# A change to a kernel

A Trainium2 kernel in raw Bass. Each change is traced through the code before it is run; then its result is given, and at the end why.

## The inputs

From the reference program:

~~~python
D_MODEL = 2048
BATCH = 1
SEQ = 256
DEPTH = 1
DEC_BATCH = 8
DEC_SEQ = 4
PAST_LEN = 256
PAGE_SIZE = 128
N_HEADS = 16
HEAD_DIM = 64
D_ATTN = N_HEADS * HEAD_DIM
D_CONV = 1024
CONV_W = 3
D_FF = ((8 * D_MODEL // 3 + 255) // 256) * 256
Q_BLOCK = 128
RMS_EPS = 1e-6
ATTN_SCALE = HEAD_DIM ** -0.5
FORGET_BIAS_INIT = 4.0
IN_SIZES = (D_ATTN, D_ATTN, D_ATTN, N_HEADS, D_CONV, D_CONV, D_CONV, D_MODEL, D_MODEL)
N_IN = sum(IN_SIZES)
kernel_name = "fox_shortconv_gated_hybrid_step"
_drawn_inputs = setup_inputs
def setup_inputs(seed: int = 0) -> dict:
    key = jax.random.key(seed)
    ks = jax.random.split(key, 24)
    n_pages = PAST_LEN // PAGE_SIZE
    n_pool = (DEC_BATCH * n_pages * 5) // 4
    nrm = lambda k, shape, s=1.0: jax.random.normal(k, shape, jnp.float32) * s
    page_table = jax.random.permutation(ks[0], n_pool)[:DEC_BATCH * n_pages]
    page_table = page_table.reshape(DEC_BATCH, n_pages).astype(jnp.int32)
    return {
        "x_prompt": nrm(ks[1], (BATCH, SEQ, D_MODEL)),
        "x_sample": nrm(ks[2], (DEC_BATCH, DEC_SEQ, D_MODEL)),
        "cache_k": nrm(ks[3], (DEPTH, n_pool, PAGE_SIZE, N_HEADS, HEAD_DIM)),
        "cache_v": nrm(ks[4], (DEPTH, n_pool, PAGE_SIZE, N_HEADS, HEAD_DIM)),
        "cache_logf": jax.nn.log_sigmoid(FORGET_BIAS_INIT + nrm(ks[5], (DEPTH, n_pool, PAGE_SIZE, N_HEADS), 0.5)),
        "state_conv": nrm(ks[6], (DEPTH, DEC_BATCH, CONV_W - 1, D_CONV)),
        "page_table": page_table,
        "c_prompt": nrm(ks[7], (BATCH, D_MODEL)),
        "c_sample": nrm(ks[8], (DEC_BATCH, D_MODEL)),
        "w_ada": nrm(ks[9], (DEPTH, D_MODEL, 6 * D_MODEL), 0.5 * D_MODEL ** -0.5),
        "b_ada": nrm(ks[10], (DEPTH, 6 * D_MODEL), 0.02),
        "g_pre1": 1.0 + nrm(ks[11], (DEPTH, D_MODEL), 0.02),
        "w_in": nrm(ks[12], (DEPTH, D_MODEL, N_IN), D_MODEL ** -0.5),
        "b_f": FORGET_BIAS_INIT + nrm(ks[13], (DEPTH, N_HEADS), 0.5),
        "w_conv": nrm(ks[14], (DEPTH, CONV_W, D_CONV), CONV_W ** -0.5),
        "w_oa": nrm(ks[15], (DEPTH, D_ATTN, D_MODEL), D_ATTN ** -0.5),
        "w_ob": nrm(ks[16], (DEPTH, D_CONV, D_MODEL), D_CONV ** -0.5),
        "w_o": nrm(ks[17], (DEPTH, D_MODEL, D_MODEL), D_MODEL ** -0.5),
        "g_post1": 1.0 + nrm(ks[18], (DEPTH, D_MODEL), 0.02),
        "g_pre2": 1.0 + nrm(ks[19], (DEPTH, D_MODEL), 0.02),
        "w_ffn_in": nrm(ks[20], (DEPTH, D_MODEL, 2 * D_FF), D_MODEL ** -0.5),
        "w_ffn_out": nrm(ks[21], (DEPTH, D_FF, D_MODEL), D_FF ** -0.5),
        "g_post2": 1.0 + nrm(ks[22], (DEPTH, D_MODEL), 0.02),
    }
def setup_inputs(seed=0):
    import zlib
    import numpy as np
    out = dict(_drawn_inputs(seed))
    spreads = {}
    factors = {'cache_logf': 8.0, 'g_post1': 8.0, 'g_pre2': 23.221, 'g_post2': 33.091}
    for name, (base, spread) in spreads.items():
        noise = np.random.default_rng([zlib.crc32(name.encode()), seed]).standard_normal(out[name].shape)
        drawn = base * np.exp(spread * noise) if base else spread * noise
        out[name] = __import__('jax').numpy.asarray(drawn.astype(out[name].dtype))
    for name, factor in factors.items():
        out[name] = (out[name] * factor).astype(out[name].dtype)
    return out
~~~

## The kernel

This version passes the check below. Parts that the changes do not touch are left out, as marked.

~~~python
from contextlib import ExitStack, contextmanager
import numpy as np
import concourse.bass as bass
import concourse.mybir as mybir
from concourse.alu_op_type import AluOpType as ALU
F32 = mybir.dt.float32
F32R = mybir.dt.float32r
I32 = mybir.dt.int32
ACT = mybir.ActivationFunctionType
AX = mybir.AxisListType
P = 128
EPS = 1e-6
MASKED = -1e30
RAW = 4
SPLIT = 2
SK = 4
SN = 512
MT = SN // P
NMOD = 6
class Own:
    def __init__(self, eng, sem):
        self.eng, self.sem, self.n, self.turn = eng, sem, 0, 0
    def mark(self, ins):
        ins.then_inc(self.sem, 1)
        self.n += 1
# ... lines 26 to 28 left out
    def wait(self, n=None):
        self.eng.wait_ge(self.sem, (self.n if n is None else n) + self.turn)
# ... lines 31 to 39 left out
def layer(nc, x_prompt, x_sample, cache_k, cache_v, cache_logf, state_conv, page_table, c_prompt,
          c_sample, w_ada, vectors, w_in, w_f, b_f, w_oa, w_ob, w_o, w_ffn_in, w_ffn_out, y_prompt, y_sample, k_prompt, v_prompt, logf_prompt,
          conv_prompt, k_sample, v_sample, logf_sample, conv_sample):
    _, TP, D = x_prompt.shape
    SB, ST, _ = x_sample.shape
    TS = SB * ST
    NT = TP + TS
    _, POOL, PAGE, H, DH = cache_k.shape
# ... lines 48 to 52 left out
    KT = D // P
# ... lines 54 to 56 left out
    NC = 1 + SB
    SCALE = DH ** -0.5
    PAST = NPG * PAGE
# ... lines 60 to 64 left out
    PER_HALF = 3 * KT // SK
# ... lines 66 to 72 left out
    MIXES = D // SN
    PER_MIX = 2 * (KT // SK) + 2 * (KA // SK)
    N_O = N_MIX + MIXES * PER_MIX
    PER_O = KT // SK
    N_F1 = N_O + MIXES * PER_O
# ... lines 78 to 98 left out
    SPARE = 2
# ... lines 100 to 105 left out
    ADA_MAIN = A_QKV + len(ADA_AT)
    O_ADA = 3
    ADA_T = ADA_MAIN + O_ADA
# ... lines 109 to 111 left out
    PIECE = 2
# ... lines 113 to 125 left out
    with ctx:
        def sem(name):
            return ctx.enter_context(nc.semaphore(name))
        base = -(-nc.sbuf_base // 64) * 64
        at = [base]
        def place(name, shape, dt=F32, where=None):
            size = 4 * int(np.prod(shape[1:]))
            if where is None:
                where = at[0]
                at[0] += -(-size // 32) * 32
            assert where % 32 == 0, name
            return nc.alloc_sbuf_tensor_at(name, shape, dt, offset=where)
# ... lines 138 to 146 left out
        modG = place("modG", [P, KT, NC])
# ... lines 148 to 174 left out
        off_act = at[0]
# ... lines 176 to 223 left out
        after = place("after", [P, P], where=R + 3 * DA * 4 + TP * 4)
# ... lines 225 to 244 left out
        assert w <= off_split + 2 * SPLIT * SK * SN * 4, w - off_split
# ... lines 246 to 248 left out
        assert w <= top
        y_hi = place("y_hi", [P, KC, NT], F32R, where=o_qkv)
        y_lo = place("y_lo", [P, KC, NT], F32R, where=o_qkv + B_ACT8)
        m_T = place("m_T", [P, KT, NT], where=o_qkv + 2 * B_ACT8)
# ... lines 253 to 260 stand in the diff
        rstd1 = place("rstd1", [P, NT], where=o_sel)
        roots = place("roots", [P, 12], where=o_sel + NT * 4)
        diag2 = place("diag2", [P, 3, P], where=tail)
        base_x = place("base_x", [P, NT], where=o_qkv + 2 * B_ACT8 + 2 * SK * SN * 4)
        assert o_qkv + 2 * B_ACT8 + 2 * SK * SN * 4 + NT * 4 <= tail
        x1A = place("x1A", [P, KT, NT], where=off_act + KT * NT * 4)
# ... lines 267 to 273 stand in the diff
        f_T = place("f_T", [P, KT, NT], where=R + KF * NT * 4)
        assert KF * NT * 4 + KT * NT * 4 <= tail - R
        sg = place("sg", [P, MT, NT], where=tail)
        y_rows = place("y_rows", [P, 3, D], where=R)
        bank = [ctx.enter_context(nc.psum_tensor(f"bank{b}", [P, 512], F32)) for b in range(8)]
# ... lines 279 to 285 left out
        ada_t_full = [sem(f"ada_t_full{s}") for s in range(RAW)]
        s_out, s_kout = sem("out_done"), sem("kout_done")
        raw_turn, mm_turn, ada_turn, bank_turn = (sem(n) for n in (
            "raw_turn", "mm_turn", "ada_turn", "bank_turn"))
# ... lines 290 to 293 left out
        s_st, st_ps, x_ps = sem("state_in"), sem("st_ps"), sem("x_ps")
        x_dve, shift_in, hi_first, lo_first = (sem(n) for n in ("x_dve", "shift_in", "hi_first", "lo_first"))
        ada_copied, ada_T, ada_mods, ada_turned = (sem(n) for n in (
            "ada_copied", "ada_T", "ada_mods", "ada_turned"))
# ... lines 298 to 303 stand in the diff
            "diag2_done", "base_ps", "cross_done", "r_done", "c_done", "cq_ps"))
        strips_ps, strips_out = sem("strips_ps"), sem("strips_out")
        hi_half, lo_half = sem("hi_half"), sem("lo_half")
        sumsq_done, diag_done, diag_ps = sem("sumsq_done"), sem("diag_done"), sem("diag_ps")
# ... lines 308 to 329 left out
        own_act, own_dve, own_pool, own_sp = sem("own_act"), sem("own_dve"), sem("own_pool"), sem("own_sp")
# ... lines 331 to 353 left out
        def copy_row(eng, copy, n):
            dst = row_tile(n)
            eng.wait_ge(rowT_ps, n + 1)
            copy(dst, bank[ROW_BANK[n]][0:dst.shape[0], :]).then_inc((rowT_a, rowT_d)[n % 2], 1)
# ... lines 358 to 370 left out
        def _(sp):
            def load_ada(m, s, src, ring=ada):
                sp.wait_ge(ada_turn, m + 1)
# ... lines 374 to 377 left out
            def load_first(v):
                if v < 2 * SPARE:
                    src = w_ada[(1 - v % 2) * MIXES].rearrange("q p a n -> (q p a n)").rearrange(
                        "(h q p a n) -> h q p a n", h=2, q=SK, p=P, a=SK)
                    for q in range(SK):
                        if v >= SPARE:
                            sp.wait_ge(ada_turn, SK * (v - 1) + q + 1)
# ... lines 385 to 464 left out
            def load_pages(s, kv):
# ... lines 466 to 474 left out
                for pg, r in enumerate(pages):
# ... lines 476 to 495 left out
            def load_group(ga, ring):
                for q in range(SK):
                    load_ada(SK * ga + q, q, slot(w_ada, ga - SPARE, q), ring)
            with sp.Fori(0, O_ADA) as i:
                load_o(i)
                sp.wait_ge(mm_turn, MT * (SPLIT + N_O))
                sp.wait_ge(m_done, MIXES + 1)
                load_group(ADA_MAIN + i, ada_o)
            load_o(O_ADA)
            load_group(ADA_T, ada_o)
            def load_t(q):
                sp.dma_start(ada_t[q][:, :, :],
                             slot(w_ada, ADA_T + 1 - SPARE, q)).then_inc(ada_t_full[q], 16)
            sp.wait_ge(act_hi, H_HI + 2 + 4)
            sp.wait_ge(act_lo, 6 + 4)
            for q in range(2):
                load_t(q)
# ... lines 513 to 525 stand in the diff
            load_f1(0, None, True)
            load_f1(1, ADA_F)
            with sp.Fori(1 + F_ADA, F1S) as i:
                load_f1(i)
# ... lines 530 to 540 left out
        def _(pe):
            def product(n, first, last, G, kt0, hi, lo, buf, between=None, inside=None, tiles=SK, banks=0, half=None):
                if half is None:
# ... lines 544 to 546 left out
                for mt in range(MT):
                    if mt == MT // 2 and half is not None:
                        pe.wait_ge(raw_turn, RAW + n + 1)
                    if mt == 2 and between is not None:
                        ada_transpose(between)
                    if inside is not None:
                        inside(mt)
                    if first and G is not None:
                        pe.wait_ge(bank_turn, BT + MT * G + mt + 1)
                    cols = slice(mt * P, mt * P + P)
                    for a in range(tiles):
# ... lines 558 to 560 left out
                        mm = pe.matmul(acc, w_lo[buf][:, a, cols], hi[:, kt, :], start=False,
                                       stop=last and a == tiles - 1)
                    mm.then_inc(mm_turn, 1)
            def ada_slot(q, use, src, full=ada_full):
                pe.wait_ge(full[q], 16 * use)
# ... lines 566 to 568 left out
                mm.then_inc(ada_turn, 1)
            def ada_rows(v, ring=ada, full=ada_full, use=1, first=True, last=True, parts=range(SK)):
                for q in parts:
                    k = SK * v + q
                    pe.wait_ge(full[q], 16 * use)
                    for a in range(SK):
                        mm = pe.matmul(bank[4][32 * a:32 * a + 32, :], cT[:, k, :], ring[q][:, a, :], start=first and q == 0,
                                       stop=last and q == SK - 1, tile_position=(0, 32 * a))
                    mm.then_inc(ada_turn, 1)
# ... lines 578 to 583 left out
            pe.sem_inc(mm_turn, MT * SPLIT)
            pe.sem_inc(ada_turn, RAW)
# ... lines 586 to 663 left out
            def first_product():
# ... lines 665 to 667 left out
                for mt in range(MT):
                    pe.wait_ge(bank_turn, BT + MT * G_UCB + mt + 1)
# ... lines 670 to 676 left out
                for mt in range(MT):
# ... lines 678 to 680 left out
                    pe.matmul(acc, w_lo[0][:, 1, cols], a_hi[:, 1, :], start=False, stop=True).then_inc(mm_turn, 1)
# ... lines 682 to 805 left out
            def first_rows(mt):
# ... lines 807 to 812 left out
                if mt == 3:
                    pe.wait_ge(bank_turn, BT + MT * (G_QKV + 4))
                    turn_rows(6)
                    turn_rows(7)
            for u in range(QKV):
# ... lines 818 to 828 left out
                if u == 19:
# ... lines 830 to 832 left out
                    pe.wait_ge(bank_turn, BT + MT * (G_QKV + 3))
# ... lines 834 to 837 left out
                if u == 21:
                    pe.wait_ge(sufT_done, 1)
                    pe.wait_ge(bank_turn, BT + MT * (G_QKV + 6))
# ... lines 841 to 930 left out
            pe.wait_ge(bank_turn, BT + MT * G_MIX + 2)
# ... lines 932 to 936 left out
            pe.wait_ge(bank_turn, BT + MT * (G_MIX + 1))
# ... lines 938 to 971 left out
            def mix_products(i, first=False):
                for t in range(PER_MIX):
                    n = N_MIX + PER_MIX * i + t
                    g = G_MIX + 4 * i
                    if t < 4:
                        if first and t == 0:
                            pe.wait_ge(S_max, 2 * SB)
                        product(n, t == 0, t == 3, g, SK * t, a_hi, a_lo, t % SPLIT, None,
                                last_sample if first and t == 0 else None)
                    elif t < 6:
                        if first and t == 4:
                            pe.wait_ge(sO_lo, SB)
                        product(n, t == 4, t == 5, g + 1, SK * (t - 4), o_hi, o_lo, t % SPLIT)
                    elif t < 10:
                        product(n, t == 6, t == 9, g + 2, SK * (t - 6), a_hi, a_lo, t % SPLIT)
                    else:
                        if first and t == 10:
                            pe.wait_ge(act_lo, 4 + 2)
                        product(n, t == 10, t == 11, g + 3, SK * (t - 10), y_hi, y_lo, t % SPLIT)
# ... lines 991 to 997 left out
            def o_products(i):
                for t in range(PER_O):
                    pe.wait_ge(act_lo, 6 + t + 1)
                    product(N_O + PER_O * i + t, t == 0, t == 3, G_O + i, SK * t, a_hi, a_lo, t % SPLIT)
                    if t == 2 and i < O_ADA:
                        pe.wait_ge(ada_turned, i + 1 + len(ADA_AT))
                        ada_rows(i + 1, ada_o, use=i + ADA_MAIN + 1 - SPARE)
            for i in range(O_ADA + 1):
                o_products(i)
            def sum_partitions(rows, last):
                pe.wait_ge(sqr_done, rows)
                pe.matmul(bank[7][:, 0:NT], ones[:, 0:P], sqr[:, :], start=True, stop=False)
                pe.wait_ge(sq_done, last - 1)
                pe.matmul(bank[7][:, 0:NT], ones[:, 0:P], sq4[:, MT - 2, :], start=False, stop=False)
                pe.wait_ge(sq_done, last)
                pe.matmul(bank[7][:, 0:NT], ones[:, 0:P], sq4[:, MT - 1, :], start=False, stop=True).then_inc(ms_ps, 1)
            sum_partitions(MT + LAST - 1, Q_O + KT)
            evicted = BT + MT * (G_O + O_ADA + 1)
# ... lines 1016 to 1024 stand in the diff
                mm.then_inc(strips_ps, 1)
            pe.wait_ge(ada_turned, ADA_T - A_B1)
            ada_rows(0, ada_o, use=ADA_T + 1 - SPARE, last=False, parts=(0,))
# ... lines 1028 to 1035 stand in the diff
                        pe.wait_ge(ada_turned, ADA_T + 1 - A_B1)
                pe.wait_ge(raw_turn, RAW + N_F1 + 1)
                for h in range(2):
                    if h == 0:
                        pe.wait_ge(h2_hi, 1)
                        pe.wait_ge(h2_s, 1)
                        for mt in range(MT):
                            pe.wait_ge(bank_turn, BT + MT * G_F1 + mt + 1)
# ... lines 1044 to 1051 left out
                    else:
                        ada_rows(2, ada_o, use=ADA_T + 2 - SPARE, first=False)
                        pe.wait_ge(act_lo, 10 + 1)
                    for mt in range(MT):
# ... lines 1056 to 1060 left out
                        if h == 1:
                            mm.then_inc(mm_turn, 1)
                for t in range(1, PER_F1):
                    k, part = t // 2, t % 2
                    pe.wait_ge(act_lo, 10 + k + 1)
                    product(N_F1 + t, k == 0, k == SK - 1, None, SK * k, a_hi, a_lo, t % SPLIT,
                            None, banks_free if t == 1 else None, SK, MT * part, 1 if t == 2 else None)
            def f1_products(i, v=None):
                for t in range(PER_F1):
                    pe.wait_ge(act_lo, 10 + t % 4 + 1)
                    product(N_F1 + PER_F1 * i + t, t % 4 == 0, t % 4 == 3, G_F1 + 2 * i + t // 4,
                            SK * (t % 4), a_hi, a_lo, t % SPLIT)
                    if v is not None and t == 1:
                        pe.wait_ge(ada_turned, ADA_T - A_B1 + 1)
                        ada_rows(v, ada_o, use=ADA_T + v - SPARE)
# ... lines 1076 to 1081 left out
            for t in range(2 * PER_F2):
                pe.wait_ge(act_lo, 14 + t + 1)
                product(N_F2 + t, t % k == 0, t % k == k - 1, G_F2 + t // k, SK * (t % RAW), a_hi, a_lo, t % SPLIT)
# ... lines 1085 to 1104 left out
            pe.wait_ge(bank_turn, BT + MT * (G_END + 1))
# ... lines 1106 to 1116 left out
        def _(act):
            own = Own(act, own_act)
            act.sem_inc(ada_copied, 1)
            def split_hi(n, s, use, buf):
                act.wait_ge(raw_full[s], 16 * use)
                act.wait_ge(mm_turn, MT * n + MT)
                nc.scalar.copy(w_hi[buf][:, :, :], raw[s][:, :, :]).then_inc(hi_done, 1)
            def groups_done(n, mt):
                act.wait_ge(mm_turn, MT * SPLIT + MT * n + mt + 1)
# ... lines 1126 to 1134 left out
            def copy_ada(g, cols=SN):
                act.wait_ge(ada_turn, RAW + SK * g + SK)
                act.wait_ge(ada_T, g + 1)
                nc.scalar.copy(ada_sb[:, 0:cols], bank[4][:, 0:cols]).then_inc(ada_copied, 1)
            def split_act(src, kt, dst, kd, tiles=SK):
                nc.scalar.copy(dst[:, kd:kd + tiles, :], src[:, bass.ds(kt, tiles), :]).then_inc(act_hi, 1)
# ... lines 1141 to 1149 left out
            def first_root():
# ... lines 1151 to 1161 left out
                nc.scalar.activation(small[:, 3:6], small[:, 3:6], ACT.Exp, scale=-0.5).then_inc(root_done, 1)
            def inverse_root(n, sums):
                act.wait_ge(ms_ps, sums)
                nc.scalar.activation(rstd[:, :], bank[7][:, 0:NT], ACT.Ln, scale=1.0 / D).then_inc(ms_done, 1)
                act.wait_ge(ms_done, n)
                nc.scalar.activation(rstd[:, :], rstd[:, :], ACT.Exp, scale=-0.5).then_inc(root_done, 1)
            def split_round(n):
# ... lines 1169 to 1172 left out
                act.wait_ge(mm_turn, MT * (N_UCB + n) + MT)
                nc.scalar.copy(w_hi[n % SPLIT][:, 0:HALF, :], raw[n % RAW][:, 0:HALF, :]).then_inc(hi_done, 1)
            def first_round(n, m0=0, m1=MT):
                if n == 2 * EARLY:
                    act.wait_ge(bank_turn, BT + MT * (G_UCB + n + 1))
                for mt in range(m0, m1):
                    groups_done(N_UCB + n, mt)
                    nc.scalar.copy(acc_half[round_of(n)[0]][:, mt, :], bank[mt][:, 0:NT]).then_inc(bank_turn, 1)
            first_root()
            def copy_x(j):
                act.wait_ge(x_ps, j + 1)
                dst, out = x_pair(j)
                nc.scalar.copy(dst, out).then_inc(x_act, 1)
# ... lines 1186 to 1243 left out
            def evict(u, mt):
                n, t = N_QKV + u, u % PER_HALF
                dst = (qT, kT, vT)[t // 4][:, 4 * (u // PER_HALF) + mt, :]
                groups_done(n, mt)
                if t // 4 == 0:
                    nc.scalar.mul(dst, bank[mt][:, 0:NT], SCALE).then_inc(bank_turn, 1)
                else:
                    nc.scalar.copy(dst, bank[mt][:, 0:NT]).then_inc(bank_turn, 1)
# ... lines 1252 to 1259 left out
            def new_keys(j):
                nc.scalar.copy(KTs[j][:, :, PAST:KEYS], kT[:, :, TP:NT]).then_inc(sK_new, 1)
            for u in range(QKV):
# ... lines 1263 to 1267 left out
                if u == 21:
                    act.wait_ge(sufT_ps, 1)
                    act.wait_ge(fixed, 1)
                    for b in range(4):
                        ins = nc.scalar.copy(bias_s[:, 2 * b:2 * b + 2, 0:PAST],
                                             bank[4 + b][:, :].rearrange("p (s n) -> p s n", s=2))
                    ins.then_inc(sufT_done, 1)
# ... lines 1275 to 1301 left out
            def copy_pT(s, j):
# ... lines 1303 to 1305 left out
                nc.scalar.copy(pT_p[j][:, :], bank[(2, 7)[j]][:, 0:3 * P]).then_inc(PT_out, 1)
# ... lines 1307 to 1310 left out
            def copy_pT_s(s):
# ... lines 1312 to 1317 left out
                nc.scalar.copy(pT_s[0:TS, PAST:PAST + P], bank[4][0:TS, PAST:PAST + P]).then_inc(sP_out, 1)
            def copy_o_s(s):
# ... lines 1320 to 1324 left out
                nc.scalar.copy(o_s[:, :], bank[5][:, 0:2 * P]).then_inc(sO_sb, 1)
            def pair_hi(s):
# ... lines 1327 to 1329 left out
                nc.scalar.copy(o_hi[:, s, 0:TP], bank[3][:, 0:TP]).then_inc(O_hi, 1)
            def sample_hi(s):
# ... lines 1332 to 1334 left out
                for e in range(2):
                    rows, src = sample_out(e)
                    ins = nc.scalar.copy(sample_cols(o_hi, rows, s), src)
                ins.then_inc(sO_hi, 1)
# ... lines 1339 to 1351 left out
            for s in range(1, SB):
                copy_pT_s(s - 1)
                exp_head(s, 1)
                if s == SB - 1:
                    act.wait_ge(raw_full[0], 16 * (R_MIX + 1))
                    nc.scalar.copy(w_hi[0][:, HALF:SK, :], raw[0][:, HALF:SK, :]).then_inc(hi_done, 1)
                exp_sample(s)
                if s == SB - 2:
# ... lines 1360 to 1363 left out
                    act.wait_ge(mm_turn, MT * N_MIX + MT)
                    nc.scalar.copy(w_hi[0][:, 0:HALF, :], raw[0][:, 0:HALF, :])
# ... lines 1366 to 1375 left out
            def split_m(c):
                act.wait_ge(mm_turn, MT * (SPLIT + N_O - PER_MIX // 2 + c + 1))
                act.wait_ge(m_done, c + 2)
                split_act(m_T, SK * c, a_hi, SK * c)
            def mix_turn(i, last, first=False):
                for t in range(PER_MIX):
                    n = N_MIX + PER_MIX * i + t
                    split_hi(n + 1, (t + 1) % RAW, R_MIX + 3 * i + (t + 1) // RAW + 1, (t + 1) % SPLIT)
# ... lines 1384 to 1390 left out
                    if t in (3, 9):
                        if t == 9:
                            act.wait_ge(m_done, i + 1)
                        for mt in range(MT):
                            groups_done(n, mt)
                            nc.scalar.activation((gate_a if t == 3 else gate_b)[:, mt, :], bank[mt][:, 0:NT],
                                                 ACT.Sigmoid).then_inc(bank_turn, 1)
                    if last and t == 10:
# ... lines 1399 to 1404 left out
            def gated(dst, n, i, done, cross=None, last=None):
                for mt in range(MT):
                    if done is not None:
                        act.wait_ge(sqr_done, done + mt + 1)
                    if cross is not None and mt == 0:
# ... lines 1410 to 1421 stand in the diff
                                         scale=modG[:, kt, 0:1].rearrange("p a n -> p (a n)")).then_inc(bank_turn, 1)
                    if mt == MT - 1:
                        last()
            def o_turn(i, first=False, last=None):
                for t in range(PER_O):
                    split_hi(N_O + PER_O * i + t + 1, (t + 1) % RAW, R_O + i + (t + 1) // RAW + 1, (t + 1) % SPLIT)
                    if first and t == 0:
                        split_m(3)
                gated(r_T, N_O + PER_O * i + PER_O - 1, i, MT * i, i + 1, last)
# ... lines 1431 to 1435 left out
            def scale_x1(p):
                act.wait_ge(x1_done, p + 1)
                for kt in range(PIECE * p, PIECE * p + PIECE):
                    ins = nc.scalar.activation(x1A[:, kt, 0:TP], xT[:, kt, 0:TP], ACT.Identity,
                                               scale=modA[:, kt, 0:1])
                ins.then_inc(x1A_done, 1)
            def split_h2(p):
                k0 = PIECE * p
                act.wait_ge(f_done, p + 1)
                for kt in range(k0, k0 + PIECE):
                    nc.scalar.activation(a_hi[:, kt, 0:TP], x1A[:, kt, 0:TP], ACT.Identity,
                                         bias=mods[:, 3 * KT + kt, 0:1])
                nc.scalar.copy(a_hi[:, k0:k0 + PIECE, TP:NT], x1A[:, k0:k0 + PIECE, TP:NT]).then_inc(act_hi, 1)
            for n, (b, total) in enumerate(((0, q_sum), (6, c_sum))):
                act.wait_ge(strips_ps, n + 1)
                nc.scalar.mul(total[:, :], bank[b][:, 0:NT], 1.0 / 32).then_inc(strips_out, 1)
            split_hi(N_F1 + 1, 1, R_F1 + 1, 1)
            act.wait_ge(ms_done, 3)
# ... lines 1454 to 1459 stand in the diff
                                 bias=mods[:, 3 * KT, 0:1]).then_inc(h2_hi, 1)
            act.wait_ge(h2_times, 2)
            nc.scalar.activation(a_hi[:, 1, 0:TP], x1A[:, 1, 0:TP], ACT.Identity,
                                 bias=mods[:, 3 * KT + 1, 0:1]).then_inc(act_hi, 1)
# ... lines 1464 to 1466 left out
            def f1_turn(i, first=False, last=False):
                for t in range(PER_F1):
                    n = N_F1 + PER_F1 * i + t
                    if first and t == 0:
# ... lines 1471 to 1473 left out
                        act.wait_ge(mm_turn, MT * (n + 2) + MT)
                        nc.scalar.copy(w_hi[0][:, :, 0:SN // 2], raw[2][:, :, 0:SN // 2]).then_inc(hi_half, 1)
                        split_h2(2)
                        split_h2(3)
                        nc.scalar.copy(w_hi[0][:, :, SN // 2:SN], raw[2][:, :, SN // 2:SN]).then_inc(hi_done, 1)
                    elif not (first and t == 1):
                        split_hi(n + 1, (t + 1) % RAW, R_F1 + 2 * i + (t + 1) // RAW + 1, (t + 1) % SPLIT)
# ... lines 1481 to 1485 left out
                    if t == (6 if first else 3):
                        act.wait_ge(bank_turn, BT + MT * (G_F1 + 2 * i + 1))
                        for mt in range(MT):
                            groups_done(n, mt)
                            nc.scalar.activation(sg[:, mt, :], bank[mt][:, 0:NT], ACT.Sigmoid).then_inc(gate_done, 1)
                    if last and t == 6:
# ... lines 1492 to 1496 left out
            def split_f1(t):
                act.wait_ge(mm_turn, MT * (SPLIT + N_F2 + t - RAW + 1))
                if t < 2:
                    act.wait_ge(bank_turn, BT + MT * (G_F1 + 2 * (t + 1) + 1))
# ... lines 1501 to 1504 left out
            for t in range(2 * PER_F2):
                n = N_F2 + t
                if t < 2 * PER_F2 - 1:
                    split_hi(n + 1, (t + 1) % RAW, R_F2 + (t + 1) // RAW + 1, (t + 1) % SPLIT)
# ... lines 1509 to 1515 left out
            def copy_x1(n):
                act.wait_ge(x1_ps, n + 1)
                nc.scalar.copy(y_tile(n), bank[Y_BANKS[n % 4][0]][:, :]).then_inc(x1_rows, 1)
# ... lines 1519 to 1522 left out
            nc.scalar.activation(roots[:, 0:3], roots[:, 0:3], ACT.Exp, scale=-0.5).then_inc(root_done, 1)
# ... lines 1524 to 1526 left out
        def _(dve):
# ... lines 1528 to 1533 left out
            def groups_done(n, mt):
                dve.wait_ge(mm_turn, MT * SPLIT + MT * n + mt + 1)
            def seqs(ap, kts):
                return ap.rearrange("p k (s t) -> p k s t", s=SB)
            def cond(tile, k0, kts):
                return tile[:, k0:k0 + kts, 1:NC].unsqueeze(3).broadcast_to([P, kts, SB, ST])
# ... lines 1540 to 1553 left out
            def copy_x(j):
                dve.wait_ge(x_ps, j + 1)
                dst, out = x_pair(j)
                nc.vector.tensor_copy(dst, out).then_inc(x_dve, 1)
# ... lines 1558 to 1598 left out
            def add_rows(n, part, first):
                dve.wait_ge(ada_turn, RAW + SK * (A_B1 + n + 1 + 2 * (n >= ADA_T - A_B1)))
# ... lines 1601 to 1633 left out
            def prepare_shift(visit, c, a0=0, a1=SK):
# ... lines 1635 to 1638 left out
                ins = tt(v, v, cond(mods, k0, a1 - a0), ALU.add)
                ins.then_inc(x_upd, 1)
                dve.wait_ge(x_upd, c + 1)
            def first_shift():
# ... lines 1643 to 1648 left out
                tt(seqs(a_hi[:, 0:HALF, TP:NT], HALF), v, cond(mods, 0, HALF), ALU.add).then_inc(x_early, 1)
                own.mark(tt(v, v, cond(mods, 0, HALF), ALU.add))
            def first_lo():
                for a in range(PIECE):
# ... lines 1653 to 1656 left out
                    ins = stt(a_lo[:, a, 0:TP], xn[0][:, a, 0:TP], mods[:, a, 0:1], a_hi[:, a, 0:TP].bitcast(F32),
# ... lines 1658 to 1663 left out
                ins.then_inc(early_lo, 1)
            def h_lo(c, h=None):
                k0 = SK * c
                for a0 in range(0, SK, PIECE) if h is None else (PIECE * h,):
# ... lines 1668 to 1671 left out
                    ins = tt(a_lo[:, k0 + a0:k0 + a0 + PIECE, TP:NT], xn[c % 2][:, a0:a0 + PIECE, TP:NT],
                             a_hi[:, k0 + a0:k0 + a0 + PIECE, TP:NT].bitcast(F32), ALU.subtract)
                ins.then_inc(act_lo, 1)
# ... lines 1675 to 1684 left out
            def split_round(n):
# ... lines 1686 to 1689 left out
                tt(w_lo[n % SPLIT][:, 0:HALF, :], raw[n % RAW][:, 0:HALF, :],
                   w_hi[n % SPLIT][:, 0:HALF, :].bitcast(F32), ALU.subtract).then_inc(raw_turn, 1)
            def later_round(n):
                dst = acc_half[round_of(n)[0]]
                if n in (EARLY, 2 * EARLY + 2):
                    dve.wait_ge(bank_turn, BT + MT * (G_UCB + n + 1))
                for mt in range(MT):
                    groups_done(N_UCB + n, mt)
                    tt(dst[:, mt, :], bank[mt][:, 0:NT], dst[:, mt, :], ALU.add).then_inc(bank_turn, 1)
# ... lines 1699 to 1708 left out
            dve.sem_inc(bank_turn, KT)
# ... lines 1710 to 1758 left out
            def make_z(half, u, C, n):
                dve.wait_ge(bank_turn, BT + MT * (G_UCB + n + 2))
# ... lines 1761 to 1820 left out
            def copy_lf():
                dve.wait_ge(lfr_ps, 1)
                for b in range(3):
                    rows = min(P, NT - b * P)
                    ins = nc.vector.tensor_copy(lfr[0:rows, b, :], bank[6][0:rows, H * b:H * b + H])
                ins.then_inc(lfr_done, 1)
# ... lines 1827 to 1834 left out
            def copy_sums():
# ... lines 1836 to 1838 left out
                for j in range(2):
                    rows = suf[j][:, :, :, 0, :].rearrange("p s c (q t) -> p (s c) q t", t=ST)
                    src = bank[7][:, n * j:n * j + n].rearrange("p (s q) -> p s q", q=4)
                    ins = nc.vector.tensor_copy(rows, src.unsqueeze(3).broadcast_to([P, n // 4, 4, ST]))
                ins.then_inc(suf_done, 1)
# ... lines 1844 to 1871 left out
            for u in range(QKV):
# ... lines 1873 to 1885 left out
                if u == 3:
                    own.wait()
                    for mt in range(MT):
                        ins = tt(yT[:, MT + mt, :], acc_B1[:, mt, :], conv[:, mt, :], ALU.mult)
                        if mt < MT - 1:
                            own.mark(ins)
                    ins.then_inc(y_made, 1)
# ... lines 1893 to 1955 left out
            def sample_lo(s):
# ... lines 1957 to 1959 left out
                for e in range(2):
                    rows, src = sample_out(e)
                    ins = tt(sample_cols(o_lo, rows, s), src, sample_cols(o_hi, rows, s).bitcast(F32), ALU.subtract)
                ins.then_inc(sO_lo, 1)
# ... lines 1964 to 1988 left out
            def mix_turn(i, last, first=False):
                for t in range(PER_MIX):
# ... lines 1991 to 1997 left out
                    if t == 5:
                        for mt in range(MT):
                            groups_done(n, mt)
                            tt(m_T[:, bass.ds(MT * i + mt, 1), :].rearrange("p a n -> p (a n)"), bank[mt][:, 0:NT],
                               gate_a[:, mt, :], ALU.mult).then_inc(bank_turn, 1)
# ... lines 2003 to 2005 left out
                    if t == 11:
                        for mt in range(MT):
                            groups_done(n, mt)
                            tt(gate_b[:, mt, :], bank[mt][:, 0:NT], gate_b[:, mt, :], ALU.mult).then_inc(bank_turn, 1)
                        dve.wait_ge(bank_turn, BT + MT * (G_MIX + 4 * i + 3 + 2))
# ... lines 2011 to 2040 left out
            def cross_c(c):
                dve.wait_ge(sqr_done, MT + MT * (c + 1))
                dve.wait_ge(bank_turn, BT + MT * (G_O + c + 2))
                gate_samples(r_T, c)
                own.wait()
                cross_sum(c, xT, r_T, c_sum)
            def cross_q(c):
                cross_sum(c, r_T, r_T, q_sum)
# ... lines 2049 to 2052 left out
            def o_turn(i):
                for t in range(PER_O):
                    split_lo(N_O + PER_O * i + t + 1, (t + 1) % RAW, (t + 1) % SPLIT)
# ... lines 2056 to 2064 left out
                    if i == O_ADA and t == 2:
                        dve.wait_ge(ada_mods, ADA_T + 1)
# ... lines 2067 to 2071 left out
            for i in range(O_ADA + 1):
                o_turn(i)
            i = O_ADA
            for mt in range(MT):
# ... lines 2076 to 2086 stand in the diff
                return tile[:, PIECE * p:PIECE * p + PIECE, :]
            def add_normed(src, done, before_last):
                def times(p):
                    if p == PIECES - 2:
# ... lines 2091 to 2094 left out
                    own.mark(tt(v, v, rstd[:, :].unsqueeze(1).broadcast_to([P, PIECE, NT]), ALU.mult))
# ... lines 2096 to 2103 left out
            def h2_lo(p):
# ... lines 2105 to 2109 left out
                ins = tt(a_lo[:, k0:k0 + PIECE, TP:NT], x1A[:, k0:k0 + PIECE, TP:NT],
                         a_hi[:, k0:k0 + PIECE, TP:NT].bitcast(F32), ALU.subtract)
                if p % 2:
                    ins.then_inc(act_lo, 1)
# ... lines 2114 to 2125 left out
            def x1_times(p):
                v = piece(r_T, p)
                own.mark(tt(v, v, rstd[:, :].unsqueeze(1).broadcast_to([P, PIECE, NT]), ALU.mult))
                return own.n
            def x1_add(p, n):
                own.wait(n)
                tt(piece(xT, p), piece(xT, p), piece(r_T, p), ALU.add).then_inc(x1_done, 1)
            def x1_samples(p):
                dve.wait_ge(x1_done, p + 1)
                k0 = PIECE * p
                v = seqs(x1A[:, k0:k0 + PIECE, TP:NT], PIECE)
                own.mark(tt(v, seqs(xT[:, k0:k0 + PIECE, TP:NT], PIECE), cond(modA, k0, PIECE), ALU.mult))
# ... lines 2138 to 2140 left out
                x1_add(p + 1, second)
                x1_samples(p)
                x1_samples(p + 1)
            inverse_root(2, M_O + 1, 2)
# ... lines 2145 to 2150 stand in the diff
                k0 = PIECE * p
                dve.wait_ge(x1A_done, p + 1)
                own.wait()
                v = piece(x1A, p)
                own.mark(tt(v, v, rstd1[:, :].unsqueeze(1).broadcast_to([P, PIECE, NT]), ALU.mult))
                own.wait()
                v = x1A[:, k0:k0 + PIECE, TP:NT].rearrange("p k (s t) -> p k s t", s=SB)
                tt(v, v, mods[:, 3 * KT + k0:3 * KT + k0 + PIECE, 1:NC].unsqueeze(3).broadcast_to(
# ... lines 2159 to 2162 left out
            def h2_tiles():
# ... lines 2164 to 2170 left out
                shift = mods[:, 3 * KT:3 * KT + PIECE, 1:NC].unsqueeze(3).broadcast_to([P, PIECE, SB, ST])
# ... lines 2172 to 2187 left out
            def split_half(n, h):
                cols = slice(SN // 2 * h, SN // 2 * h + SN // 2)
                ins = tt(w_lo[0][:, :, cols], raw[2][:, :, cols], w_hi[0][:, :, cols].bitcast(F32), ALU.subtract)
                ins.then_inc((lo_half, raw_turn)[h], 1)
            def f1_turn(i, first=False, last=False, v=None):
                for t in range(PER_F1):
                    n = N_F1 + PER_F1 * i + t
# ... lines 2195 to 2223 left out
                    if t == (6 if first else 3):
                        for mt in range(MT):
                            dve.wait_ge(gate_done, MT * i + mt + 1)
                            tt(sg[:, mt, :], bank[mt][:, 0:NT], sg[:, mt, :], ALU.mult).then_inc(bank_turn, 1)
# ... lines 2228 to 2230 left out
                    if t == 7:
                        if first:
                            dve.wait_ge(bank_turn, BT + MT * (G_F1 + 2))
                        for mt in range(MT):
                            groups_done(n, mt)
                            tt(hid[:, bass.ds(MT * i + mt, 1), :].rearrange("p a n -> p (a n)"),
                               bank[MT * first + mt][:, 0:NT], sg[:, mt, :], ALU.mult).then_inc(bank_turn, 1)
# ... lines 2238 to 2248 left out
            def gate_f(g):
                dve.wait_ge(bank_turn, BT + MT * (G_F2 + g + 2))
# ... lines 2251 to 2285 left out
        def _(pool):
# ... lines 2287 to 2335 left out
            pool.wait_ge(ada_turn, RAW + SK * ADA_MAIN)
# ... lines 2337 to 2342 left out
            g.tensor_copy(newk[32:32 + ST, :].rearrange("u (s t) -> u s t", s=SB),
                          c4[:, :].unsqueeze(1).broadcast_to([ST, SB, ST])).then_inc(fixed, 1)
# ... lines 2345 to 2354 left out
            def samples_q(s):
                if s > 0:
                    pool.wait_ge(sS_ps, s)
                for e in range(2):
                    rows = slice(DH * e, DH * e + DH)
                    dst = q_bd[rows, :, :].rearrange("p c (r x) -> p c r x", r=2)[:, :, :, ST * e:ST * e + ST]
                    ins = g.tensor_copy(dst, sample_cols(qT, rows, s))
                ins.then_inc(sQ, 1)
            pool.wait_ge(bank_turn, BT + MT * (G_QKV + 5))
# ... lines 2364 to 2389 left out
def laid_out(inputs):
    at = dict(inputs)
    D, DA, H = inputs["x_prompt"].shape[2], inputs["w_oa"].shape[1], inputs["b_f"].shape[1]
# ... lines 2393 to 2410 left out
def kernel(**inputs):
# ... lines 2412 to 2421 left out
    SB, ST, _ = arrays["in_x_sample"].shape
    L, _, _, H, DH = arrays["in_cache_k"].shape
# ... lines 2424 to 2431 left out
~~~

## The check

Each version is built for the chip and then run in the instruction-level simulator with its race detector on. The run must end, and the outputs must be finite and agree with the reference within bounds. A version can fail by a data race, a semaphore race, a deadlock, NaN or inf, wrong values, a read of memory that it has not written, or a refusal by the build. The simulator fills memory that was never written with NaN and refuses most reads of bytes that still belong to an earlier tile.

## Change 1, to the kernel above

~~~diff
--- before.py
+++ after.py
@@ -253,8 +253,8 @@
         gate_a = place("gate_a", [P, MT, NT], where=R + 2 * B_ACT8)
         gate_b = place("gate_b", [P, MT, NT], where=R + 2 * B_ACT8 + MT * NT * 4)
         r_T = place("r_T", [P, KT, NT], where=R)
-        c_last = place("c_last", [P, MT, NT], where=off_act)
-        q_last = place("q_last", [P, MT, NT], where=off_act + MT * NT * 4)
+        c_last = place("c_last", [P, MT, NT], where=off_act + 2 * SK * NT * 4)
+        q_last = place("q_last", [P, MT, NT], where=off_act + (KT + 2 * SK) * NT * 4)
         c_sum = place("c_sum", [P, NT], where=o_sel)
         q_sum = place("q_sum", [P, NT], where=o_sel + NT * 4)
         assert o_sel + 2 * NT * 4 <= o_bf
@@ -267,7 +267,7 @@
         ada_o = [place(f"ada_o{s}", [P, SK, SN], where=R + KT * NT * 4 + s * SK * SN * 4) for s in range(RAW)]
         assert R + KT * NT * 4 + RAW * SK * SN * 4 <= o_qkv + 2 * B_ACT8
         ada_t = [place(f"ada_t{s}", [P, SK, SN], where=o_qkv + 2 * B_ACT8 + s * SK * SN * 4) for s in range(2)]
-        ada_t += [place(f"ada_t{2 + j}", [P, SK, SN], where=off_act + j * KT * NT * 4 + 2 * SK * NT * 4) for j in range(2)]
+        ada_t += [place(f"ada_t{2 + j}", [P, SK, SN], where=off_act + j * KT * NT * 4) for j in range(2)]
         assert SK * SN * 4 <= 2 * SK * NT * 4
         assert o_qkv + 2 * B_ACT8 + 2 * SK * SN * 4 <= tail
         hid = place("hid", [P, KF, NT], where=R)
@@ -298,6 +298,7 @@
         sq_done, sqr_done, ms_ps, ms_done, root_done, x1_done, x1A_done, f_done = (sem(n) for n in (
             "sq_done", "sqr_done", "ms_ps", "ms_done", "root_done", "x1_done", "x1A_done", "f_done"))
         rstd_ready = sem("rstd_ready")
+        q_done, s_done = sem("q_done"), sem("s_done")
         h2_first, h2_times, h2_hi, h2_s, h2_lo_first = (sem(n) for n in (
             "h2_first", "h2_times", "h2_hi", "h2_s", "h2_lo_first"))
         diag2_done, base_ps, cross_done, r_done, c_done, cq_ps = (sem(n) for n in (
@@ -513,13 +514,14 @@
             def load_f1(i, ga=None, first=False):
                 for t in range(PER_F1):
                     part, k = (t % 2, t // 2) if first else (t // 4, t % 4)
+                    if first and t == 3:
+                        sp.wait_ge(mm_turn, MT * (SPLIT + N_F1 - 2))
+                        for q in range(2, SK):
+                            load_t(q)
                     load_w(N_F1 + PER_F1 * i + t, t % RAW, slot(w_ffn_in, part * F1S + i, k))
                     if first and t == 3:
-                        sp.wait_ge(mm_turn, MT * (SPLIT + N_F1))
-                        for q in range(2, SK):
-                            load_t(q)
-                        for q in range(SK):
-                            sp.wait_ge(ada_turn, RAW + SK * ADA_T + q + 1)
+                        for q, used in enumerate((1, 4, 5, 6)):
+                            sp.wait_ge(ada_turn, RAW + SK * ADA_T + used)
                             sp.dma_start(ada_o[q][:, :, :], slot(w_ada, ADA_T + 2 - SPARE, q)).then_inc(ada_full[q], 16)
                     if ga is not None and t == 2:
                         load_group(ga, ada_o)
@@ -1016,9 +1018,11 @@
             def add_strip(b, a, tile, first, last):
                 return pe.matmul(bank[b][32 * a:32 * a + 32, 0:NT], ones[:, 0:32], tile, start=first, stop=last,
                                  tile_position=(0, 32 * a))
-            pe.wait_ge(c_done, MT)
+            pe.wait_ge(q_done, MT)
             pe.wait_ge(bank_turn, evicted + MT)
             for b, last, total in ((0, q_last, q_sum), (6, c_last, c_sum)):
+                if b == 6:
+                    pe.wait_ge(c_done, MT)
                 add_strip(b, 0, total[:, :], True, False)
                 for a in (1, 2, 3, 0):
                     mm = add_strip(b, a, last[:, a, :], a > 0, True)
@@ -1028,8 +1032,9 @@
             for n, (b, total) in enumerate(((1, q_sum), (2, c_sum))):
                 pe.wait_ge(strips_out, n + 1)
                 pe.matmul(bank[b][:, 0:NT], ones[:, 0:P], total[:, :], start=True, stop=True).then_inc(cq_ps, 1)
-            ada_rows(0, ada_o, use=ADA_T + 1 - SPARE, last=False, parts=(1, 2, 3))
-            ada_rows(1, ada_t, ada_t_full, first=False, last=False)
+            ada_rows(1, ada_t, ada_t_full, first=False, last=False, parts=(3, 2))
+            ada_rows(0, ada_o, use=ADA_T + 1 - SPARE, first=False, last=False, parts=(1, 2, 3))
+            ada_rows(1, ada_t, ada_t_full, first=False, last=False, parts=(0, 1))
             def first_f1():
                 def banks_free(mt):
                     if mt == 0:
@@ -1410,12 +1415,14 @@
                         act.wait_ge(cross_done, cross)
                     groups_done(n, mt)
                     kt = bass.ds(MT * i + mt, 1)
+                    samples = dst[:, kt, TP:NT].rearrange("p a n -> p (a n)")
+                    if last is not None:
+                        nc.scalar.copy(samples, bank[mt][:, TP:NT]).then_inc(s_done, 1)
                     nc.scalar.activation(sq4[:, mt, :], bank[mt][:, 0:NT], ACT.Square).then_inc(sq_done, 1)
-                    nc.scalar.activation(dst[:, kt, 0:TP].rearrange("p a n -> p (a n)"), bank[mt][:, 0:TP],
-                                         ACT.Identity, scale=modG[:, kt, 0:1].rearrange("p a n -> p (a n)"))
-                    ins = nc.scalar.copy(dst[:, kt, TP:NT].rearrange("p a n -> p (a n)"), bank[mt][:, TP:NT])
+                    ins = nc.scalar.activation(dst[:, kt, 0:TP].rearrange("p a n -> p (a n)"), bank[mt][:, 0:TP],
+                                               ACT.Identity, scale=modG[:, kt, 0:1].rearrange("p a n -> p (a n)"))
                     if last is None:
-                        ins.then_inc(bank_turn, 1)
+                        nc.scalar.copy(samples, bank[mt][:, TP:NT]).then_inc(bank_turn, 1)
                         continue
                     ins.then_inc(r_done, 1)
                     nc.scalar.activation(q_last[:, mt, 0:TP], bank[mt][:, 0:TP], ACT.Square,
@@ -1454,6 +1461,7 @@
             nc.scalar.activation(rstd1[:, :], sq4[:, 1, :], ACT.Ln, scale=-2.0).then_inc(ms_done, 1)
             act.wait_ge(ms_done, 4)
             nc.scalar.activation(rstd1[:, :], rstd1[:, :], ACT.Exp, scale=-0.5).then_inc(root_done, 1)
+            act.wait_ge(ada_turn, RAW + SK * ADA_T + 3)
             scale_x1(0)
             act.wait_ge(h2_times, 1)
             nc.scalar.activation(a_hi[:, 0, 0:TP], x1A[:, 0, 0:TP], ACT.Identity,
@@ -2076,11 +2084,12 @@
                 kt = MT * i + mt
                 if mt < MT - 2:
                     add_square(mt, MT * i + Q_O + mt + 1, MT * i + MT + mt)
-                dve.wait_ge(r_done, mt + 1)
+                dve.wait_ge(s_done, mt + 1)
                 v = seqs(r_T[:, kt:kt + 1, TP:NT], 1)
                 own.mark(tt(v, v, cond(modG, kt, 1), ALU.mult))
                 own.wait()
-                own.mark(tt(q_last[:, mt, TP:NT], r_T[:, kt, TP:NT], r_T[:, kt, TP:NT], ALU.mult))
+                tt(q_last[:, mt, TP:NT], r_T[:, kt, TP:NT], r_T[:, kt, TP:NT], ALU.mult).then_inc(q_done, 1)
+                dve.wait_ge(r_done, mt + 1)
                 tt(c_last[:, mt, :], xT[:, kt, :], r_T[:, kt, :], ALU.mult).then_inc(c_done, 1)
             dve.sem_inc(sqr_done, 1)
             def piece(tile, p):
@@ -2145,6 +2154,7 @@
             n = x1_times(0)
             second_root()
             x1_add(0, n)
+            dve.wait_ge(ada_turn, RAW + SK * ADA_T + 3)
             x1_samples(0)
             refine_root(3, rstd1)
             def h2_times_rstd(p):
~~~

### Trace

1. The diff in order.
- `c_last` moves to `off_act + 2*SK*NT*4`, `q_last` to `off_act + (KT+2*SK)*NT*4`.
- `ada_t[2]`, `ada_t[3]` move to `off_act + j*KT*NT*4`.
- New semaphores `q_done`, `s_done`.
- SP: `load_t(2)`, `load_t(3)` go before the load of F1 product 3, with a lower `mm_turn` threshold. The `ada_o` reloads wait for counts 1, 4, 5, 6.
- PE: the strips wait `q_done` first, and `c_done` only at bank 6. `ada_rows` parts run in a new order on bank 4.
- ACT `gated`: with `last`, the sample copy comes first and increments `s_done`. Without it, the order is unchanged.
- ACT and DVE: new waits `ada_turn >= RAW + SK*ADA_T + 3` before the first `x1A` writes.
- DVE tail loop: waits `s_done`, writes `q_last` samples with `q_done`, then waits `r_done` for `c_last`.

2. Bytes. NT = 256 + 32 = 288, so one kt is 1152 B. KT = 16 gives 18432 B per activation tile; 2*SK*NT*4 = 9216; one ada slot is 4*512*4 = 8192. From `off_act`:
- `ada_t[2]` [0, 8192)
- `c_last` [9216, 13824)
- `ada_t[3]` [18432, 26624)
- `q_last` [27648, 32256)
- `x1A` [18432, 36864)

The four moved tiles are disjoint, and all starts are multiples of 32. The placements of `a_hi` and `a_lo` are left out. The `x1A` address and the former pairing fit `a_hi` at 0 and `a_lo` at 18432, so `ada_t[2]` lies on `a_hi` kt 0..7, `c_last` on `a_hi` kt 8..11, `ada_t[3]` on `a_lo`/`x1A` kt 0..7, and `q_last` on kt 8..11 there.

3. Does the earlier DMA overwrite operands still being read? SP waits `MT*(SPLIT+N_F1-2)`. The count starts with `pe.sem_inc(mm_turn, MT*SPLIT)` and gains MT per product, so products up to N_F1-3 are done. N_F1-1 is t=3 of the last o group (kt 12..15), N_F1-2 is t=2 (kt 8..11), and N_F1-3 is t=1 (kt 4..7). Readers of kt 0..7 are finished, since TensorE matmuls complete in program order by the Trainium skill's TensorE page. The writers of those tiles came before the products through `act_lo`. The still pending t=2 and t=3 read from byte 9216 and 27648 up, beyond both slots. Closed.

4. Do `c_last` and `q_last` overwrite t=2's operands (kt 8..11)? ACT writes `q_last` after `groups_done(n, mt)` with n = N_F1-1, so mt 0 of t=3 has finished and all of t=2 before it. DVE writes after `s_done` or `r_done`, both incremented after that wait. t=3 reads kt 12..15 only. Closed.

5. Who overwrites the slots before PE reads them? `ada_turn` stands at RAW + SK*ADA_T before this group, as the old SP wait `RAW + SK*ADA_T + q + 1` also assumed.
- `ada_rows(0, parts=(0,))` gives +1.
- `ada_rows(1, ada_t, parts=(3, 2))` gives +2 for `ada_t[3]`, +3 for `ada_t[2]`.
- `ada_o[1..3]` give +4, +5, +6; `ada_t[0]`, `ada_t[1]` give +7, +8.

ACT's first `x1A` write is `scale_x1(0)`, behind +3. Its first `a_hi[:, 0, 0:TP]` write comes later still. The first printed `x1_samples` call has the same wait on DVE, and `h2_tiles` is later in DVE's printed definition order; its call site is left out. By its data it needs `x1A` samples that `x1_samples(0)` makes, so it follows the wait. Threshold +3 covers both slots in `off_act`.

6. `ada_o` reloads: q=0..3 wait +1, +4, +5, +6, which are the matmuls that read `ada_o[0..3]`. Each slot waits for its own matmuls, so nothing is reloaded early. Closed.

7. Does the part order disturb bank 4? `start=first and q == 0` holds only for `ada_rows(0, parts=(0,))`, where `first` is the default True. The next three calls have `first=False`, and none has `last`. Each k = SK*v + q pairs with its own ring slot: v=1, q=3 uses cT[7] and `ada_t[3]`, loaded by `slot(w_ada, ADA_T+1-SPARE, 3)`. All eight k occur once: 0; 7, 6; 1, 2, 3; 4, 5. A sum in another order is the same within rounding. Had the swapped part carried q=0 with `first`, bits would have been cleared; it does not.

8. Does PE's earlier wait on `ada_t_full[3]` deadlock? SP issues F1 loads 0, 1, 2, whose raw slots free with the splits of o products. It then waits for product N_F1-3 and issues both slots before load 3 and before any `ada_turn` wait. None of these needs the strips. PE then passes `ada_rows(1, (3,2))`, releasing ACT and DVE at +3. ACT's steps before its wait need `strips_ps`, `raw_full` for N_F1+1 (loaded already), `mm_turn` for it (the o products) and `ms_done`; what PE supplies for them, such as the o products, strips and `cq_ps`, stands before these `ada_rows`. The waits for `ada_turned` and `ada_full` at part 0 are unchanged. No cycle in printed lines.

9. `gated` with `last`, mt = 0..3: wait bank group, copy samples to `r_T[:, kt, TP:NT]`, `s_done` = mt+1; square into `sq4`; prompt columns, `r_done` = mt+1. DVE at `s_done` mt+1 multiplies the samples in place while ACT writes `[0:TP]`: disjoint bytes. No later ACT line printed here touches these samples. `own.mark` then `own.wait()` orders the product before `q_last` reads it. `c_last` reads prompt columns after `r_done` and samples after the same `own.wait()`. DVE reads no PSUM here, so no bank meeting with ACT. The copy is SBUF from PSUM, legal on ScalarE.

10. Is the dropped mark on the `q_last` multiply missed? `own.n` is a Python count that waits read, so later thresholds shrink with it. Its consumer is PE, now by `q_done`. Nothing printed reads `q_last` on DVE.

11. PE strips. For b=0 PE reads `q_sum` and `q_last`. Prompt columns: ACT's squares, covered by `bank_turn >= evicted + MT` as before. Samples: `q_done >= 4`. `q_sum`: written by `cross_q` for earlier groups; the call lines are left out, but they lie in the `o_turn` part of DVE's program, before the tail loop, and `cross_sum` of the last earlier group must precede the `q_done` increments in DVE's strict FIFO, with `own.wait()` between. Bank 0 is free by `bank_turn`. For b=6 the wait `c_done >= 4` precedes the first read of `c_sum` and `c_last`. Both waits still dominate their reads.

12. ACT's `mul` into `q_sum` may now run while DVE is still on `c_last`. DVE then reads `xT` and `r_T` and writes `c_last`; none is `q_sum`. `roots` and `rstd1` share `o_sel` bytes but come after `strips_out` as before.

13. Reuse of the moved tiles. `scale_x1(4)` and `split_h2(4)` write kt 8..9 on ACT after `strips_ps >= 2`. DVE's `x1_samples(4)` follows the +3 wait, and those matmuls complete after the strips. So PE's reads of `q_last` and `c_last` precede all overwriting.

14. `gated` without `last`: activation, then the copy carrying `bank_turn`. Same as before. Two more semaphores; the total cannot be formed from printed lines.

15. Weighing. No fault was met. The riskiest new access is the earlier DMA into `ada_t[2]` and `ada_t[3]`, over activations and the later `x1A`. It is closed in front by `sp.wait_ge(mm_turn, MT * (SPLIT + N_F1 - 2))` and behind by the two `ada_turn ... + 3` waits. Remaining risk lies in the left-out placements and `o_turn` lines. The forecast is a pass.

Verdict before the run: it passes the check (chance of passing: 88 in 100).

### Result

The version passed the check. It also gave the right result on a Trainium2 chip.

## Why change 1 passed

A near version failed with a data race:

~~~text
PsumBankConflict: PSUM bank conflict (core 0): DVE READ(bank0) and the earlier Activation READ(bank0) both use PSUM bank 0, partitions 0-31, and nothing orders them: the earlier instruction is Activation instruction #424 and engine DVE is only synchronized with Activation instructions through #422.
Prior Instruction I-12245 : ACT Activation out=[dt.float32@q_last_151_set:[[1152, 128], [1, 256]]] in=[dt.float32@bank0_set:[[512, 128], [1, 256]], 0, dt.float32@modG_56_set+108:[[144, 128], [1, 1]], 0] func=ActivationFunctionType.Square  update:S[bank_turn]++1
[cut]
~~~

From that version to this one:

~~~diff
--- before.py
+++ after.py
@@ -299,5 +299,5 @@
             "sq_done", "sqr_done", "ms_ps", "ms_done", "root_done", "x1_done", "x1A_done", "f_done"))
         rstd_ready = sem("rstd_ready")
-        q_done = sem("q_done")
+        q_done, s_done = sem("q_done"), sem("s_done")
         h2_first, h2_times, h2_hi, h2_s, h2_lo_first = (sem(n) for n in (
             "h2_first", "h2_times", "h2_hi", "h2_s", "h2_lo_first"))
@@ -1416,10 +1416,12 @@
                     groups_done(n, mt)
                     kt = bass.ds(MT * i + mt, 1)
+                    samples = dst[:, kt, TP:NT].rearrange("p a n -> p (a n)")
+                    if last is not None:
+                        nc.scalar.copy(samples, bank[mt][:, TP:NT]).then_inc(s_done, 1)
                     nc.scalar.activation(sq4[:, mt, :], bank[mt][:, 0:NT], ACT.Square).then_inc(sq_done, 1)
                     ins = nc.scalar.activation(dst[:, kt, 0:TP].rearrange("p a n -> p (a n)"), bank[mt][:, 0:TP],
                                                ACT.Identity, scale=modG[:, kt, 0:1].rearrange("p a n -> p (a n)"))
                     if last is None:
-                        nc.scalar.copy(dst[:, kt, TP:NT].rearrange("p a n -> p (a n)"),
-                                       bank[mt][:, TP:NT]).then_inc(bank_turn, 1)
+                        nc.scalar.copy(samples, bank[mt][:, TP:NT]).then_inc(bank_turn, 1)
                         continue
                     ins.then_inc(r_done, 1)
@@ -2083,7 +2085,7 @@
                 if mt < MT - 2:
                     add_square(mt, MT * i + Q_O + mt + 1, MT * i + MT + mt)
-                groups_done(N_F1 - 1, mt)
-                own.mark(tt(seqs(r_T[:, kt:kt + 1, TP:NT], 1), seqs(bank[mt][:, TP:NT].unsqueeze(1), 1), cond(modG, kt, 1),
-                            ALU.mult))
+                dve.wait_ge(s_done, mt + 1)
+                v = seqs(r_T[:, kt:kt + 1, TP:NT], 1)
+                own.mark(tt(v, v, cond(modG, kt, 1), ALU.mult))
                 own.wait()
                 tt(q_last[:, mt, TP:NT], r_T[:, kt, TP:NT], r_T[:, kt, TP:NT], ALU.mult).then_inc(q_done, 1)
~~~

The place most easily broken is the DVE tail loop, which starts before ACT has finished with `bank[mt]`. After `s_done`, ACT still reads the bank for the `sq4` square, the scaled prompt columns and the `q_last` square.

The near version had only `groups_done(N_F1 - 1, mt)`, a wait on PE, directly before DVE's read of `bank[mt][:, TP:NT]`; no wait there covered ACT's remaining reads of the bank. The message names that bank: DVE READ(bank0) against Activation instruction #424, the Square into `q_last` (I-12245). DVE was ordered only through #422. The columns are disjoint (ACT 0 to 255, DVE from 256), but both reads use bank 0.

The deciding rule stands in the message and in the Trainium skill's PSUM page: two engines may not access one bank and quadrant together, reads against reads included. The page measured ScalarE and VectorE reads colliding on trn2.

Here ACT itself does `nc.scalar.copy(samples, bank[mt][:, TP:NT]).then_inc(s_done, 1)`. DVE waits `s_done` and multiplies `v` inside `r_T` in SBUF, so it has no PSUM operand there. Its samples are disjoint from ACT's `[0:TP]` write, and `c_last` waits for `r_done`.

The moved DMA slots are held by `MT * (SPLIT + N_F1 - 2)` in front and the two `ada_turn` waits at +3 behind.

The trace in hindsight. The forecast was right. Step 9 decided the near version's hazard: "DVE reads no PSUM here", with disjoint `r_T` columns. Steps 3 and 5 closed the moved slots; recounted, products through N_F1-3 are done, and +2 and +3 release `ada_t[3]` and `ada_t[2]`. Step 15 ranked the DMA as riskiest; the near run failed at the bank read instead. Step 2 inferred where `a_hi` and `a_lo` lie, step 5 the call of `h2_tiles`, step 11 the `cross_q` call. The pass leaves no race or hang from those inferences in the simulator, and the chip result was right.

To carry over. When a change lets a second engine start earlier on a matmul result, list every PSUM read that the first engine still has to make of that bank, since disjoint columns do not separate them; a sample copy into SBUF by the first engine, with its own semaphore, does.
